# A change to a kernel

A Trainium2 kernel in Tile for eight cores. Each change is traced through the code before it is run; then its result is given, and at the end why.

## The inputs

From the reference program:

~~~python
D_MODEL = 1024
BATCH = 1
SEQ = 512
DEPTH = 4
N_MIXERS = 3
N_ATTN_LAYERS = (DEPTH + 2) // 3
N_CONV_LAYERS = (DEPTH + 1) // 3
N_POOL_LAYERS = DEPTH // 3
N_HEADS = 8
HEAD_DIM = D_MODEL // N_HEADS // 2
ROT_DIM = HEAD_DIM // 4
ROPE_THETA = 500000.0
Q_BLOCK = 128
LAMBDA_STD = 0.1
CONV_WIDTH = 31
POOL_WINDOWS = (2, 4, 8, 16)
N_POOL_GROUPS = len(POOL_WINDOWS)
POOL_GROUP = D_MODEL // N_POOL_GROUPS
D_FF = int(math.ceil(8 * D_MODEL / 3 / 256) * 256)
ALPHA = float((2 * DEPTH) ** 0.25)
BETA = float((8 * DEPTH) ** -0.25)
LN_EPS = 1e-5
kernel_name = 'hybrid_diffattn_conformer_pool_deepnorm'
_drawn_inputs = setup_float32
def setup_float32(seed: int = 0) -> dict:
    key = jax.random.key(0)
    ks = jax.random.split(key, 24)
    D = D_MODEL
    f32 = jnp.float32
    nrm = lambda k, shape, s: jax.random.normal(k, shape, f32) * s
    return {
        'x': nrm(ks[0], (BATCH, SEQ, D), 1.0),
        'attn_wqkv': nrm(ks[1], (N_ATTN_LAYERS, D, 3 * D), D ** -0.5),
        'attn_wo': nrm(ks[2], (N_ATTN_LAYERS, D, D), BETA * D ** -0.5),
        'attn_lambda': nrm(ks[3], (N_ATTN_LAYERS, 4, HEAD_DIM), LAMBDA_STD),
        'attn_subln_g': 1.0 + nrm(ks[4], (N_ATTN_LAYERS, 2 * HEAD_DIM), 0.02),
        'conv_pw1_w': nrm(ks[5], (N_CONV_LAYERS, D, 2 * D), D ** -0.5),
        'conv_pw1_b': nrm(ks[6], (N_CONV_LAYERS, 2 * D), 0.02),
        'conv_dw_w': nrm(ks[7], (N_CONV_LAYERS, CONV_WIDTH, D), CONV_WIDTH ** -0.5),
        'conv_dw_b': nrm(ks[8], (N_CONV_LAYERS, D), 0.02),
        'conv_ln_g': 1.0 + nrm(ks[9], (N_CONV_LAYERS, D), 0.02),
        'conv_ln_b': nrm(ks[10], (N_CONV_LAYERS, D), 0.02),
        'conv_pw2_w': nrm(ks[11], (N_CONV_LAYERS, D, D), BETA * D ** -0.5),
        'conv_pw2_b': nrm(ks[12], (N_CONV_LAYERS, D), 0.02),
        'pool_w': nrm(ks[13], (N_POOL_LAYERS, N_POOL_GROUPS, POOL_GROUP, POOL_GROUP), BETA * POOL_GROUP ** -0.5),
        'pool_b': nrm(ks[14], (N_POOL_LAYERS, D), 0.02),
        'pool_scale': 1.0 + nrm(ks[15], (N_POOL_LAYERS, D), 0.1),
        'ffn_w13': nrm(ks[16], (DEPTH, D, 2 * D_FF), D ** -0.5),
        'ffn_w2': nrm(ks[17], (DEPTH, D_FF, D), BETA * D_FF ** -0.5),
        'ln1_g': 1.0 + nrm(ks[18], (DEPTH, D), 0.02),
        'ln1_b': nrm(ks[19], (DEPTH, D), 0.02),
        'ln2_g': 1.0 + nrm(ks[20], (DEPTH, D), 0.02),
        'ln2_b': nrm(ks[21], (DEPTH, D), 0.02),
    }
def setup_float32(seed=0):
    import zlib
    import numpy as np
    out = dict(_drawn_inputs(seed))
    spreads = {}
    factors = {'attn_lambda': 5.94,
     'attn_subln_g': 22.256,
     'conv_pw1_b': 8.0,
     'conv_dw_b': 8.0,
     'conv_ln_g': 24.937,
     'conv_ln_b': 23.495,
     'conv_pw2_b': 4.548,
     'pool_b': 4.57,
     'pool_scale': 3.584}
    for name, (base, spread) in spreads.items():
        noise = np.random.default_rng([zlib.crc32(name.encode()), seed]).standard_normal(out[name].shape)
        drawn = base * np.exp(spread * noise) if base else spread * noise
        out[name] = __import__('jax').numpy.asarray(drawn.astype(out[name].dtype))
    for name, factor in factors.items():
        out[name] = (out[name] * factor).astype(out[name].dtype)
    return out
def setup_inputs():
    return {k: jnp.asarray(v).astype(jnp.bfloat16) for k, v in setup_float32(0).items()}
~~~

## The kernel

This version passes the check below.

~~~python
import math
import numpy as np
import ml_dtypes
import concourse.bass as bass
from concourse import mybir
G8 = [list(range(8))]
BF = mybir.dt.bfloat16
F32 = mybir.dt.float32
ALU = mybir.AluOpType
ACTF = mybir.ActivationFunctionType
AX = mybir.AxisListType
ET = mybir.EngineType
D = 1024
S = 512
HC = 352
DEPTH = 4
NT = 4
ALPHA = float((2 * DEPTH) ** 0.25)
EPS = 1e-5
R8 = ("core_a", "core_b", "hbm")
R4 = ("core_a", "core_b")
MT = [(0, 128), (128, 128), (256, 96)]
SEM = 0.15
WQ = (5.5, 7.0, 8.4)
ACT_LOAD = 1.28
ARR = 0.6
TICK = 3.41
WARM = 3060
LATE = {}
PEC = 1.0 / 1950.0
def input_shard_spec():
    return {
        "ffn_w2": (None, R8, None),
        "attn_wo": (None, R8, None),
        "conv_pw2_w": (None, R8, None),
        "conv_dw_w": (None, None, R8),
        "conv_dw_b": (None, R8),
        "conv_ln_g": (None, R8),
        "conv_ln_b": (None, R8),
        "pool_w": (None, R4, None, "hbm"),
        "pool_b": (None, R8),
        "pool_scale": (None, R8),
    }
def _tables():
    bf = ml_dtypes.bfloat16
    ident = np.eye(128, dtype=np.float32)
    qq = np.arange(128)
    mask = np.where(qq[None, :] <= qq[:, None], 0.0, -1e30).astype(np.float32)
    spread = np.zeros((128, 128), np.float32)
    spread[qq // 16, qq] = 1.0
    blk = ((qq[:, None] % 16 == qq[None, :] % 16) / 1024.0).astype(np.float32)
    inv = 500000.0 ** (-np.arange(0, 16, 2, dtype=np.float32) / np.float32(16))
    ang = np.arange(S, dtype=np.float32)[:, None] * inv[None, :].astype(np.float32)
    cos, sin = np.cos(ang).astype(np.float32), np.sin(ang).astype(np.float32)
    rope = np.concatenate([cos, cos, -sin, sin], 1).reshape(NT, 128, 32).transpose(1, 0, 2)
    pm = np.zeros((4, 3, 128, 128), np.float32)
    for g, w in enumerate((2, 4, 8, 16)):
        for to in range(128):
            for k in range(w):
                ti = to - k
                if ti >= 0:
                    pm[g, 0, ti, to] += 1.0 / min(to + 1, w)
                    pm[g, 1, ti, to] += 1.0 / w
                else:
                    pm[g, 2, 128 + ti, to] += 1.0 / w
            pm[g, 0, to, to] -= 1.0
            pm[g, 1, to, to] -= 1.0
    cb = np.concatenate([ident, mask, spread], 1).astype(bf)
    cf = np.concatenate([ident, blk, rope.reshape(128, NT * 32)], 1).astype(np.float32)
    return dict(cb=cb, cf=cf, pm=pm.astype(bf))
class Plan:
    def __init__(self, banks, late):
        self.free = {}
        self.banks = {k: [0.0] * n for k, n in banks.items()}
        self.gens = []
        self.stage = {}
        self.job = {}
        self.work = {}
        self.late = late
        self.table = None
        self.last = 0.0
    def add(self, gen):
        g = [gen, None]
        self._next(g, None)
        self.gens.append(g)
    def _next(self, g, val):
        try:
            g[1] = g[0].send(val)
        except StopIteration:
            g[1] = None
    def release(self, kind, i, t):
        self.banks[kind][i] = t + SEM
    def run(self, dry=False):
        while True:
            cand = []
            for n, g in enumerate(self.gens):
                it = g[1]
                if it is None:
                    continue
                opts, ready, prio, bank, emit = it
                if callable(ready):
                    ready = ready()
                    if ready == math.inf:
                        continue
                bi, bt = None, 0.0
                if bank:
                    fr = self.banks["F"]
                    if bank == "F":
                        bi = min(range(len(fr)), key=lambda i: fr[i])
                        bt = fr[bi]
                    else:
                        bi = sorted(range(len(fr)), key=lambda i: fr[i])[:bank]
                        bt = fr[bi[-1]]
                    if bt == math.inf:
                        continue
                best = None
                for opt in opts:
                    e, dur = opt[0], opt[1]
                    tab = opt[2] if len(opt) > 2 else None
                    if e == "A" and self.table is None:
                        dur += ACT_LOAD
                    elif tab and tab != self.table:
                        dur += ACT_LOAD
                    dur *= 0.7 if e == 'P' else 1.0
                    st = max(self.free.get(e, 0.0), ready, bt)
                    if e == "PE" and self.work.get(int(st / TICK) - 1, 0.0) < WARM:
                        dur *= 1.62
                    c = (st + (0 if len(opts) == 1 else dur * 0.5), st, e, dur, tab)
                    if best is None or c < best:
                        best = c
                late = self.late.get((n, self.stage.get(n, 0)), 0.0)
                cand.append((best, (prio + late, self.job.get(n, 0.0), ready, n), g, bank, bi, emit))
            if not cand:
                assert all(g[1] is None for g in self.gens), "plan is stuck"
                return
            first = min(cand, key=lambda c: (c[0][1], c[1]))
            lim = first[0][1] + self.late.get("window", 0.0)
            same = [c for c in cand if c[0][2] == first[0][2] and c[0][1] <= lim]
            (_, st, e, dur, tab), (_, _, _, n), g, bank, bi, emit = min(same, key=lambda c: c[1])
            end = st + dur
            self.free[e] = end
            self.last = max(self.last, end)
            if e == "PE":
                k = int(st / TICK)
                slow = 1.62 if self.work.get(k - 1, 0.0) < WARM else 1.0
                self.work[k] = self.work.get(k, 0.0) + dur / slow / PEC
            if e == "A":
                self.table = tab or self.table or "exp"
            if bank:
                for i in ([bi] if bank == "F" else bi):
                    self.banks["F"][i] = math.inf
            res = None
            if not dry:
                res = emit(e, bi) if bank else emit(e)
            self._next(g, (end + (0.05 if e == "PE" else 0.0), bi, res))
def kernel(tc, ins, outs):
    nc = tc.nc
    out = outs[0]
    pid = nc.partition_id()
    tabs = {k: nc.inline_tensor(v, name="tab_" + k) for k, v in _tables().items()}
    V, A, PE, POOL = nc.vector, nc.scalar, nc.tensor, nc.gpsimd
    NB = 8
    plan = Plan({"F": NB}, LATE)
    def cp(e, o, i):
        if e == "V":
            V.tensor_copy(o, i)
        elif e == "A":
            A.copy(o, i)
        else:
            POOL.tensor_copy(o, i)
    with (
        tc.sbuf_pool(name="w", bufs=1) as wp,
        tc.psum_pool(name="ps", bufs=1) as pp_,
    ):
        bankF = [pp_.tile([128, 512], F32, name=f"bk{i}") for i in range(NB)]
        bankH = [b[:].bitcast(BF) for b in bankF]
        tiles = {}
        def T(name, shape, dtype):
            if name not in tiles:
                tiles[name] = wp.tile(shape, dtype, name=name)
            return tiles[name]
        cb = T("cb", [128, 384], BF)
        cf = T("cf", [128, 256 + NT * 32], F32)
        ident, maskb, spread = cb[:, 0:128], cb[:, 128:256], cb[0:8, 256:384]
        identf, blk = cf[:, 0:128], cf[:, 128:256]
        rope = cf[:, 256:].rearrange("p (t c) -> p t c", t=NT)
        xin = [T(f"sb{t}", [128, 8, 128], BF)[:].rearrange("p q f -> p (q f)") for t in range(NT)]
        xb4 = T("xb4", [128, NT, 128], BF)
        xb = [xb4[:, t, :] for t in range(NT)]
        wqkv = [T(f"wqkv{j}", [128, 8, 3, 128], BF) for j in range(2)]
        wo = [T(f"wo{j}", [128, 1024], BF) for j in range(2)]
        w13 = [T(f"w13_{l}", [128, 8, 2, HC], BF) for l in range(4)]
        w2 = [T(f"w2_{l}", [128, 3, 1024], BF) for l in range(4)]
        pw1 = T("pw1", [128, 8, 2, 128], BF)
        pw2 = T("pw2", [128, 1024], BF)
        lam = T("lam", [128, 2, 4, 64], BF)
        rows = T("rows", [38, 128], BF)
        lnr = T("lnr", [8, 17, 128], BF)
        plw = T("plw", [128, 2, 128], BF)
        plb = T("plb", [128, 128], BF)
        pls = T("pls", [128, 128], BF)
        pm = T("pm", [128, 3, 128], BF)
        XT = [T(f"XT{t}", [128, 8, 128], BF) for t in range(NT)]
        RB = [T(f"RB{t}", [128, 8, 128], BF) for t in range(NT)]
        PR = [T(f"PR{t}", [128, 128], BF) for t in range(NT)]
        FIN = [XT[t][:].rearrange("f q p -> f (q p)") for t in range(NT)]
        STR = [T(f"STR{t}", [128, 8, 2], F32) for t in range(NT)]
        kT = [T(f"kT{j}", [128, 512], BF) for j in range(2)]
        vS = [T(f"vS{j}", [128, NT, 128], BF) for j in range(2)]
        hcv = T("hcv", [128, 30 + 512], BF)
        diag = T("diag", [128, 31, 128], BF)
        ones_b = T("ones_b", [128, 1], BF)
        epsr = T("epsr", [128, 4], F32)
        avg_b = T("avg_b", [128, 1], BF)
        ones_f = T("ones_f", [128, 128], F32)
        mhalf = T("mhalf", [128, 1], F32)
        V.memset(ones_b[:], 1.0)
        V.memset(epsr[:], 0.0)
        V.memset(epsr[:, 1:2], EPS)
        V.memset(epsr[:, 3:4], EPS / 8)
        V.memset(avg_b[:], 1.0 / D)
        V.memset(ones_f[:], 1.0)
        V.memset(mhalf[:], -0.5)
        V.memset(hcv[:, 0:30], 0.0)
        last_pe = [None]
        def mm(o, lhsT, rhs, start, stop, **kw):
            last_pe[0] = PE.matmul(o, lhsT, rhs, start=start, stop=stop, **kw)
        def tr(o, i, idn=None):
            last_pe[0] = PE.transpose(o, i, ident if idn is None else idn)
        SY, SC = nc.sync, nc.scalar
        SC.dma_start(out=cb[:], in_=tabs["cb"][:])
        SY.dma_start(out=xin[0], in_=ins["x"][0, 0:128, :])
        wqsrc = [ins["attn_wqkv"][j].rearrange("(t p) (s h c) -> p t s h c", p=128, s=3, h=8) for j in range(2)]
        def ld_wq(j, s, k0=0, kn=8):
            return SY.dma_start(out=wqkv[j][:, k0:k0 + kn, s, :],
                                in_=wqsrc[j][:, k0:k0 + kn, s, bass.ds(pid, 1), :].rearrange("p t h c -> p t (h c)"))
        for s in range(3):
            ld_wq(0, s)
        SY.dma_start(out=cf[:], in_=tabs["cf"][:])
        SY.dma_start(out=xin[1], in_=ins["x"][0, 128:256, :])
        SY.dma_start(out=lam[:], in_=ins["attn_lambda"][:].unsqueeze(0).to_broadcast([128, 2, 4, 64]))
        for t in (2, 3):
            SY.dma_start(out=xin[t], in_=ins["x"][0, t * 128:(t + 1) * 128, :])
        PD = nc.gpsimd
        PD.dma_start(out=rows[36:38], in_=ins["attn_subln_g"][:])
        PD.dma_start(out=rows[0:31], in_=ins["conv_dw_w"][0])
        PD.dma_start(out=rows[31:32], in_=ins["conv_dw_b"][:])
        PD.dma_start(out=rows[32:33], in_=ins["conv_ln_g"][:])
        PD.dma_start(out=rows[33:34], in_=ins["conv_ln_b"][:])
        PD.dma_start(out=rows[34:36], in_=ins["conv_pw1_b"].rearrange("l (s r c) -> r (l s) c", s=2, r=8)[bass.ds(pid, 1)].rearrange("r s c -> (r s) c"))
        for i, nm in enumerate(("ln1_g", "ln1_b", "ln2_g", "ln2_b")):
            PD.dma_start(out=lnr[:, i:16:4], in_=ins[nm].rearrange("l (q f) -> q l f", q=8))
        PD.dma_start(out=lnr[:, 16:17], in_=ins["conv_pw2_b"].rearrange("l (q f) -> q l f", q=8))
        xv = ins["x"][0].rearrange("(t s p) (q f) -> s q p t f", t=NT, s=8, p=16, q=8)
        for q in range(8):
            SY.dma_start(out=xb4[q * 16:(q + 1) * 16], in_=xv[bass.ds(pid, 1), q].rearrange("s p t f -> (s p) t f"))
        w13src = [ins["ffn_w13"][l].rearrange("(t p) (s r c) -> p t s r c", p=128, s=2, r=8) for l in range(4)]
        p1src = ins["conv_pw1_w"][0].rearrange("(t p) (s r c) -> p t s r c", p=128, s=2, r=8)
        def pieces():
            for l in range(4):
                if l in (0, 3):
                    j = l // 3
                    if j:
                        for s in range(3):
                            for k0 in range(0, 8, 2):
                                yield 0.37, 0.6, lambda j=j, s=s, k0=k0: ld_wq(j, s, k0, 2)
                    yield 0.76, 0.3, lambda j=j: SY.dma_start(out=wo[j][:], in_=ins["attn_wo"][j])
                if l == 1:
                    for k0 in range(0, 8, 2):
                        for s in range(2):
                            yield 0.37, 0.6, lambda k0=k0, s=s: SY.dma_start(
                                out=pw1[:, k0:k0 + 2, s, :],
                                in_=p1src[:, k0:k0 + 2, s, bass.ds(pid, 1), :].rearrange("p t r c -> p t (r c)"))
                    yield 0.76, 1.0, lambda: SY.dma_start(out=pw2[:], in_=ins["conv_pw2_w"][0])
                if l == 2:
                    yield 0.4, 1.0, lambda: SY.dma_start(out=plw[:], in_=ins["pool_w"][0, 0].rearrange("(t p) f -> p t f", p=128))
                    yield 0.1, 0.4, lambda: SY.dma_start(out=plb[:], in_=ins["pool_b"][:].to_broadcast([128, 128]))
                    yield 0.1, 0.4, lambda: SY.dma_start(out=pls[:], in_=ins["pool_scale"][:].to_broadcast([128, 128]))
                    yield 0.5, 0.6, lambda: SY.dma_start(out=pm[:], in_=tabs["pm"][bass.ds(pid // 2, 1)].rearrange("r c i o -> i (r c) o"))
                gap = 0.2 if l == 0 else 0.6
                for k0 in range(0, 8, 2):
                    for s in range(2):
                        yield 0.55, gap, lambda l=l, k0=k0, s=s: SY.dma_start(
                            out=w13[l][:, k0:k0 + 2, s, :],
                            in_=w13src[l][:, k0:k0 + 2, s, bass.ds(pid, 1), :].rearrange("p t r c -> p t (r c)"))
                for i in range(2):
                    yield 0.8, gap, lambda l=l, i=i: SY.dma_start(out=w2[l][:, i], in_=ins["ffn_w2"][l, i * 128:(i + 1) * 128])
                yield 0.6, gap, lambda l=l: SY.dma_start(out=w2[l][0:96, 2], in_=ins["ffn_w2"][l, 256:352])
        def weights():
            at = 11.0
            for dur, gap, fn in pieces():
                def emit(e, fn=fn):
                    d = fn()
                    if last_pe[0] is not None:
                        tc.add_manual_dep(d.ins, last_pe[0].ins.name,
                                          mybir.DependencyInfo(mybir.DependencyClass.Sync, mybir.DependencyReason.DATA),
                                          reason="paced load")
                    return d
                end, _, _ = yield ([("DMA", dur)], at, 2, None, emit)
                at = end + gap
        rowsT = T("rowsT", [128, 38], F32)
        hbg = T("hbg", [128, 1], F32)
        nlam = T("nlam", [128, 2], F32)
        sg = T("sg", [128, 2], F32)
        lnp = T("lnp", [128, 17, 128], BF)
        G1, B1, G2, B2 = (lnp[:, i:16:4] for i in range(4))
        pb2 = lnp[:, 16]
        dwb, cg, cbeta, b1a = (rowsT[:, c:c + 1] for c in (31, 32, 33, 34))
        avail = {}
        def need(r, *names):
            return lambda: max([r] + [avail.get(n, math.inf) for n in names])
        def setup():
            lprod = T("lprod", [128, 2, 2, 64], F32)
            lsum = T("lsum", [128, 2, 2], F32)
            lexp = T("lexp", [128, 2, 2], F32)
            lv = lam[:].rearrange("p l (a b) d -> p l a b d", b=2)
            def e1(e):
                for j in range(2):
                    V.tensor_tensor(out=lprod[:, j], in0=lv[:, j, :, 0, :], in1=lv[:, j, :, 1, :], op=ALU.mult)
                V.tensor_reduce(out=lsum[:], in_=lprod[:], axis=AX.X, op=ALU.add)
                A.activation(lexp[:], lsum[:], ACTF.Exp)
                for j, i in ((0, 0), (1, 3)):
                    li = 0.8 - 0.6 * math.exp(-0.3 * i)
                    V.tensor_scalar(out=nlam[:, j:j + 1], in0=lexp[:, j, 1:2], scalar1=lexp[:, j, 0:1], scalar2=-li, op0=ALU.subtract, op1=ALU.add)
            end, _, _ = yield ([("V", 1.5)], 11.5, 0, None, e1)
            avail["nlam"] = end + SEM
            def e2(e, b):
                tr(bankH[b][:, 0:38], rows[:], ident[0:38, 0:38])
            end, b, _ = yield ([("PE", 0.14)], 10.0, 0, "F", e2)
            def e3(e):
                V.tensor_copy(rowsT[:], bankH[b][:, 0:38])
                V.tensor_scalar(out=hbg[:], in0=rowsT[:, 35:36], scalar1=0.5, scalar2=None, op0=ALU.mult)
                for j, i in ((0, 0), (1, 3)):
                    li = 0.8 - 0.6 * math.exp(-0.3 * i)
                    V.tensor_scalar(out=sg[:, j:j + 1], in0=rowsT[:, 36 + j:37 + j], scalar1=1.0 - li, scalar2=None, op0=ALU.mult)
            end, _, _ = yield ([("V", 0.44)], end + SEM, 0, None, e3)
            plan.release("F", b, end)
            avail["rows"] = end + SEM
            dwt = T("dwt", [128, 31], F32)
            def e6(e):
                V.tensor_scalar(out=dwt[:], in0=rowsT[:, 0:31], scalar1=0.5, scalar2=None, op0=ALU.mult)
            end, _, _ = yield ([("V", 0.1)], end + 0.06, 1, None, e6)
            avail["dwt"] = end + SEM
        def diags():
            for k in range(31):
                def e7(e, k=k):
                    POOL.tensor_scalar(out=diag[:, k, :], in0=ident, scalar1=dwt_()[:, k:k + 1], scalar2=None, op0=ALU.mult)
                end, _, _ = yield ([("P", 0.57)], need(0.0, "dwt"), 3, None, e7)
            avail["diag"] = end + SEM
        def dwt_():
            return tiles["dwt"]
        def norms():
            for i in (0, 1, 4, 2, 3):
                n = 512 if i < 4 else 128
                rdy = (16.0, 34.0, 70.0, 105.0, 36.0)[i]
                def e4(e, bi, i=i, n=n):
                    mm(bankF[bi][:, 0:n], spread, lnr[:, 4 * i:4 * i + n // 128].rearrange("q l f -> q (l f)"), True, True)
                end, b, _ = yield ([("PE", n * PEC)], rdy, 3, "F", e4)
                def e5(e, b=b, i=i, n=n):
                    cp(e, lnp[:, 4 * i:4 * i + n // 128].rearrange("p l f -> p (l f)"), bankF[b][:, 0:n])
                end, _, _ = yield ([("V", 0.6), ("A", 0.48)], end + SEM, 1, None, e5)
                plan.release("F", b, end)
                avail[f"ln{i}"] = end + SEM
        allb = XT + RB + PR + STR
        engines = {ET.PE, ET.Activation, ET.DVE, ET.Pool, ET.SP}
        with tc.collective(replica_groups=G8, shared_outs=[t[:] for t in allb], sems=68) as cx:
            sems = list(cx.sems)
            def xfer(dst, src, ready, dma, **kw):
                def e1(e):
                    s = sems.pop(0)
                    inc = cx.remote_dma_broadcast_einops(dst, src, remote_sem=s, **kw)
                    cx.wait_inc(s, inc, acquire=[dst])
                end, _, _ = yield ([("P", 0.08)], ready + SEM, 0, None, e1)
                end, _, _ = yield ([("DMA", dma)], end + 0.4, 0, None, lambda e: None)
                return end + ARR
            def to_xt(src, t, ready):
                def e1(e, b):
                    tr(bankH[b][:, 0:128], src)
                end, b, _ = yield ([("PE", 0.07)], ready + SEM, 0, "F", e1)
                sx = T(f"sx{t}", [128, 128], BF)
                def e2(e):
                    cp(e, sx[:], bankH[b][:, 0:128])
                end, _, _ = yield ([("V", 0.13), ("A", 0.16)], end + SEM, 0, None, e2)
                plan.release("F", b, end)
                return (yield from xfer(XT[t][:], sx[:].rearrange("f (q p) -> f q p", q=8), end, 0.73,
                                        repeat="R f q p -> S f q (R p)"))
            def first_xt(t):
                rdy = (3.2, 9.8, 11.0, 11.8)[t]
                def e1(e, b):
                    for k in range(8):
                        tr(bankH[b][:, k * 128:(k + 1) * 128], xin[t][:, k * 128:(k + 1) * 128])
                end, b, _ = yield ([("PE", 8 * 0.07)], rdy, 0, "F", e1)
                def e2(e):
                    V.tensor_copy(XT[t][:].rearrange("f q p -> f (q p)"), bankH[b][:])
                end, _, _ = yield ([("V", 0.62)], end + SEM, 0, None, e2)
                plan.release("F", b, end)
                return end
            def project(t, ready, lhs, w_of, nk, scale=None, sready=0.0):
                sb = T(f"sb{t}", [128, 8, 128], BF)
                sbf = sb[:].rearrange("p q f -> p (q f)")
                done = []
                bs = []
                for hf in range(2):
                    def e1(e, b, hf=hf):
                        for m in range(nk):
                            mm(bankF[b][:], lhs(m), w_of(m)[:, hf * 512:(hf + 1) * 512], m == 0, m == nk - 1)
                    end, b, _ = yield ([("PE", nk * 512 * PEC)], ready + SEM, 1, "F", e1)
                    bs.append((end, b))
                for hf in range(2):
                    end, b = bs[hf]
                    def e2(e, b=b, hf=hf):
                        if scale is None:
                            cp(e, sbf[:, hf * 512:(hf + 1) * 512], bankF[b][:])
                        elif e == "V":
                            V.tensor_scalar(out=sbf[:, hf * 512:(hf + 1) * 512], in0=bankF[b][:], scalar1=scale, scalar2=None, op0=ALU.mult)
                        else:
                            A.mul(sbf[:, hf * 512:(hf + 1) * 512], bankF[b][:], scale)
                    end, _, _ = yield ([("V", 0.6), ("A", 0.48)], max(end, sready) + SEM, 0, None, e2)
                    plan.release("F", b, end)
                    done.append(end)
                return (yield from xfer(RB[t][:], sb[:], max(done), 0.73, rearrange="R (S p) q f -> S (q p) R f"))
            def add_up(t, ready):
                rb = RB[t]
                t1 = T(f"t1_{t}", [128, 4, 128], BF)
                t2 = T(f"t2_{t}", [128, 2, 128], BF)
                def e1(e):
                    V.tensor_tensor(out=t1[:], in0=rb[:, 0:4], in1=rb[:, 4:8], op=ALU.add)
                end, _, _ = yield ([("V", 0.34)], ready, 0, None, e1)
                def e2(e):
                    V.tensor_tensor(out=t2[:], in0=t1[:, 0:2], in1=t1[:, 2:4], op=ALU.add)
                end, _, _ = yield ([("V", 0.2)], end + 0.06, 0, None, e2)
                return end, [t2[:, 0], t2[:, 1]]
            def layer_norm(t, l, ready, terms, G, B, extra=None):
                lns = [f"ln{l}"]
                st = T(f"st{t}", [128, 2], F32)
                z = T(f"z{t}", [128, 128], F32)
                cur, sc = xb[t], ALPHA
                seq = ([extra] if extra is not None else []) + terms
                for i, tm in enumerate(seq):
                    last = i == len(seq) - 1
                    o = z if last else T(f"z{i}_{t}", [128, 128], F32)
                    def e1(e, o=o, cur=cur, sc=sc, tm=tm, last=last):
                        V.scalar_tensor_tensor(out=o[:], in0=cur, scalar=sc, in1=tm, op0=ALU.mult, op1=ALU.add,
                                               accum_out=st[:, 0:1] if last else None)
                    end, _, _ = yield ([("V", 0.2)], need(ready + 0.06, *(["ln4"] if tm is extra else [])), 0, None, e1)
                    ready = end
                    cur, sc = o[:], 1.0
                def e2(e):
                    sq = T(f"sq{t}", [128, 128], BF)
                    A.activation(sq[:], z[:], ACTF.Square, accum_out=st[:, 1:2])
                me = T(f"me{t}", [128, 2], F32)
                end, _, _ = yield ([("A", 0.29)], ready + SEM, 0, None, e2)
                def e3(e, b):
                    mm(bankF[b][:, 0:2], blk, st[:], True, True)
                end, b, _ = yield ([("PE", 0.1)], end + SEM, 0, "F", e3)
                v = T(f"v_{t}", [128, 1], F32)
                rs = T(f"rs_{t}", [128, 1], F32)
                y = T(f"y_{t}", [128, 128], F32)
                def e5(e):
                    V.tensor_tensor(out=me[:], in0=bankF[b][:, 0:2], in1=epsr[:, 0:2], op=ALU.add)
                    V.scalar_tensor_tensor(out=v[:], in0=me[:, 0:1], scalar=me[:, 0:1], in1=me[:, 1:2],
                                           op0=ALU.mult, op1=ALU.subtract, reverse1=True)
                end5, _, _ = yield ([("V", 0.27)], end + SEM, 0, None, e5)
                plan.release("F", b, end5 - 0.13)
                def e6(e):
                    POOL.tensor_tensor(out=rs[:], in0=v[:], in1=mhalf[:], op=ALU.pow)
                end6, _, _ = yield ([("P", 0.5)], end5 + SEM, 0, None, e6)
                def e7(e):
                    V.scalar_tensor_tensor(out=y[:], in0=z[:], scalar=me[:, 0:1], in1=G, op0=ALU.subtract, op1=ALU.mult)
                end7, _, _ = yield ([("V", 0.27)], need(end5, *lns), 0, None, e7)
                def e8(e):
                    V.scalar_tensor_tensor(out=xb[t], in0=y[:], scalar=rs[:], in1=B, op0=ALU.mult, op1=ALU.add)
                end, _, _ = yield ([("V", 0.27)], max(end6, end7) + SEM, 0, None, e8)
                return end
            def ffn(t, l, ready):
                hid = T(f"hid{t}", [128, 3, 128], BF)
                sl = T(f"sl{t}", [128, 3, 128], BF)
                sb = T(f"sb{t}", [128, 8, 128], BF)
                sbf = sb[:].rearrange("p q f -> p (q f)")
                bk = []
                pk = []
                def up(mi, rdy):
                    c0, cn = MT[mi]
                    def mms(s):
                        for k in range(8):
                            mm(bankF[bk[mi % 2]][0:cn, s * 128:(s + 1) * 128], w13[l][:, k, s, c0:c0 + cn], XT[t][:, k, :], k == 0, k == 7)
                    def e1(e, b=None):
                        if b:
                            bk.extend(b)
                        mms(0)
                    _, b, _ = yield ([("PE", 1024 * PEC)], rdy, 1, 2 if mi == 0 else None, e1)
                    if mi == 0:
                        pk.extend(b)
                    def e1b(e):
                        mms(1)
                    end, _, _ = yield ([("PE", 1024 * PEC)], ready, 1, None, e1b)
                    return end
                def gate(mi, end):
                    cn = MT[mi][1]
                    def e2(e):
                        A.activation(sl[0:cn, mi], bankF[bk[mi % 2]][0:cn, 0:128], ACTF.Silu)
                    end, _, _ = yield ([("A", 0.16, "silu")], end + SEM, 0, None, e2)
                    def e3(e):
                        V.tensor_tensor(out=hid[0:cn, mi], in0=sl[0:cn, mi], in1=bankF[bk[mi % 2]][0:cn, 128:256], op=ALU.mult)
                    end, _, _ = yield ([("V", 0.2)], end + SEM, 0, None, e3)
                    return end
                def down(hf, ms, end):
                    def e1(e):
                        for m in ms:
                            cn = MT[m][1]
                            mm(bankF[bk[1 - hf]][:], hid[0:cn, m], w2[l][0:cn, m, hf * 512:(hf + 1) * 512], m == 0, m == 2)
                    end, _, _ = yield ([("PE", len(ms) * 512 * PEC)], end + SEM, 1, None, e1)
                    return end
                def out_(hf, end):
                    def e2(e):
                        cp(e, sbf[:, hf * 512:(hf + 1) * 512], bankF[bk[1 - hf]][:])
                    end, _, _ = yield ([("V", 0.6), ("A", 0.48)], end + SEM, 0, None, e2)
                    plan.release("F", pk[1 - hf], end)
                    return end
                u = yield from up(0, ready)
                u1 = yield from up(1, ready)
                h0 = yield from gate(0, u)
                u = yield from up(2, h0 + SEM)
                h1 = yield from gate(1, u1)
                yield from down(0, (0, 1), h1)
                h2 = yield from gate(2, u)
                d0 = yield from down(0, (2,), h2)
                d1 = yield from down(1, (0, 1, 2), h2)
                o0 = yield from out_(0, d0)
                o1 = yield from out_(1, d1)
                return (yield from xfer(RB[t][:], sb[:], max(o0, o1), 0.73, rearrange="R (S p) q f -> S (q p) R f"))
            def attention(t, j, ready):
                nk = (t + 1) * 128
                qb = []
                for sidx in range(3):
                    def e1(e, b=None, sidx=sidx):
                        o = bankF[qb[0]][:, sidx * 128:(sidx + 1) * 128] if sidx < 2 else bankF[qb[1]][:, 0:128]
                        for k in range(8):
                            mm(o, XT[t][:, k, :], wqkv[j][:, k, sidx, :], k == 0, k == 7)
                    if sidx == 0:
                        def e0(e, b):
                            qb.extend(b)
                            e1(e)
                    end, b, _ = yield ([("PE", 1024 * PEC)], max(ready, WQ[sidx] if j == 0 else 0.0), 1, 2 if sidx == 0 else None, e1 if sidx else e0)
                    if sidx == 0:
                        b2 = b
                    if sidx == 1:
                        endqk = end
                qk = T(f"qk{t}", [128, 4, 64], BF)
                qr = T(f"qr{t}", [128, 4, 16], F32)
                m1 = T(f"m1_{t}", [128, 4, 16], F32)
                mr = T(f"mr_{t}", [128, 4, 16], F32)
                def e2(e):
                    cp(e, qr[:], bankF[qb[0]][:, 0:256].rearrange("p (g d) -> p g d", g=4)[:, :, 0:16])
                    cp(e, qk[:, :, 16:64], bankF[qb[0]][:, 0:256].rearrange("p (g d) -> p g d", g=4)[:, :, 16:64])
                enda, _, _ = yield ([("A", 0.32), ("V", 0.4)], endqk + SEM, 0, None, e2)
                plan.release("F", b2[0], enda)
                def e3(e):
                    V.tensor_tensor(out=m1[:], in0=qr[:], in1=rope[:, t, 0:16].unsqueeze(1).to_broadcast([128, 4, 16]), op=ALU.mult)
                    V.tensor_tensor(out=mr[:, :, 0:8], in0=qr[:, :, 8:16], in1=rope[:, t, 16:24].unsqueeze(1).to_broadcast([128, 4, 8]), op=ALU.mult)
                    V.tensor_tensor(out=mr[:, :, 8:16], in0=qr[:, :, 0:8], in1=rope[:, t, 24:32].unsqueeze(1).to_broadcast([128, 4, 8]), op=ALU.mult)
                    V.tensor_tensor(out=qk[:, :, 0:16], in0=m1[:], in1=mr[:], op=ALU.add)
                endv, _, _ = yield ([("V", 0.5)], enda + SEM, 0, None, e3)
                def e3b(e):
                    cp(e, vS[j][:, t, :], bankF[qb[1]][:, 0:128])
                endvs, _, _ = yield ([("A", 0.16), ("V", 0.2)], end + SEM, 0, None, e3b)
                plan.release("F", b2[1], endvs)
                def e4(e, b):
                    qf = qk[:].rearrange("p g d -> p (g d)")
                    tr(bankH[b][:, 0:128], qf[:, 0:128])
                    tr(bankH[b][:, 128:256], qf[:, 128:256])
                end, b, _ = yield ([("PE", 0.14)], max(enda, endv) + SEM, 0, "F", e4)
                qT = T(f"qT{t}", [128, 128], BF)
                def e5(e):
                    if e == "V":
                        V.tensor_scalar(out=qT[:], in0=bankH[b][:, 0:128], scalar1=0.125, scalar2=None, op0=ALU.mult)
                    else:
                        A.mul(qT[:], bankH[b][:, 0:128], 0.125)
                    cp(e, kT[j][:, t * 128:nk], bankH[b][:, 128:256])
                end, _, _ = yield ([("V", 0.26), ("A", 0.32)], end + SEM, 0, None, e5)
                plan.release("F", b, end)
                avail[f"kv{j}_{t}"] = max(end, endvs) + SEM
                kvs = [f"kv{j}_{i}" for i in range(t)]
                pp = T(f"pp{t}", [128, 2, 512], BF)
                nm = T(f"nm{t}", [128, 2], F32)
                sm = T(f"sm{t}", [128, 2], F32)
                sb = []
                for m in range(2):
                    r = slice(64 * m, 64 * m + 64)
                    def e6(e, b, m=m, r=r):
                        mm(bankF[b][:, t * 128:nk], ident, maskb, True, False, skip_group_check=True)
                        mm(bankF[b][:, t * 128:nk], qT[r], kT[j][r, t * 128:nk], False, True, skip_group_check=True)
                        if t:
                            mm(bankF[b][:, 0:t * 128], qT[r], kT[j][r, 0:t * 128], True, True, skip_group_check=True)
                    end, b, _ = yield ([("PE", (nk + 128) * PEC)], need(end + SEM if m == 0 else end, *kvs), 0, "F", e6)
                    sb.append((end, b))
                ends = []
                for m in range(2):
                    end, b = sb[m]
                    def e7(e, b=b, m=m):
                        V.reduce_max(nm[:, m:m + 1], bankF[b][:, 0:nk], axis=AX.X, negate=True)
                    end, _, _ = yield ([("V", 0.07 + nk / 960)], end + SEM, 0, None, e7)
                    def e8(e, b=b, m=m):
                        A.activation(pp[:, m, 0:nk], bankF[b][:, 0:nk], ACTF.Exp, bias=nm[:, m:m + 1], scale=1.0, accum_out=sm[:, m:m + 1])
                    end, _, _ = yield ([("A", 0.24 + nk / 1200, "exp")], end + SEM, 0, None, e8)
                    plan.release("F", b, end)
                    ends.append(end)
                rc = T(f"rc{t}", [128, 1], F32)
                c1 = T(f"c1_{t}", [128, 1], F32)
                es = T(f"es{t}", [128, 1], F32)
                dg = T(f"dg{t}", [128, 128], BF)
                def e9(e):
                    V.reciprocal(rc[:], sm[:, 1:2])
                    V.scalar_tensor_tensor(out=c1[:], in0=sm[:, 0:1], scalar=rc[:], in1=nlam[:, j:j + 1], op0=ALU.mult, op1=ALU.mult)
                    V.tensor_scalar(out=dg[:], in0=ident, scalar1=c1[:], scalar2=None, op0=ALU.mult)
                    V.tensor_scalar(out=es[:], in0=sm[:, 0:1], scalar1=sm[:, 0:1], scalar2=EPS, op0=ALU.mult, op1=ALU.mult)
                end, _, _ = yield ([("V", 0.66)], need(max(ends) + SEM, "nlam"), 0, None, e9)
                end -= 0.1
                def e10(e, b):
                    for kb in range(t + 1):
                        o = bankF[b][:, kb * 128:(kb + 1) * 128]
                        mm(o, pp[:, 0, kb * 128:(kb + 1) * 128], ident, True, False)
                        mm(o, pp[:, 1, kb * 128:(kb + 1) * 128], dg[:], False, True)
                end, b, _ = yield ([("PE", 2 * nk * PEC)], end + SEM, 0, "F", e10)
                aT = T(f"aT{t}", [128, 4, 128], BF)
                def e11(e):
                    cp(e, aT[:, 0:t + 1].rearrange("p a b -> p (a b)"), bankF[b][:, 0:nk])
                end, _, _ = yield ([("V", 0.1 + nk / 960), ("A", 0.1 + nk / 1200)], end + SEM, 0, None, e11)
                plan.release("F", b, end)
                def e12(e, b):
                    for kb in range(t + 1):
                        mm(bankF[b][:, 0:128], vS[j][:, kb, :], aT[:, kb], kb == 0, kb == t)
                end, b, _ = yield ([("PE", nk * PEC)], end + SEM, 0, "F", e12)
                v = T(f"v_{t}", [128, 1], F32)
                rs = T(f"rs_{t}", [128, 1], F32)
                oT = T(f"oT{t}", [128, 128], BF)
                sq = T(f"sq{t}", [128, 128], BF)
                def e18(e):
                    V.tensor_scalar(out=oT[:], in0=bankF[b][:, 0:128], scalar1=sg[:, j:j + 1], scalar2=None, op0=ALU.mult)
                endo, _, _ = yield ([("V", 0.26)], need(end + SEM, "rows"), 0, None, e18)
                def e13(e):
                    A.activation(sq[:], bankF[b][:, 0:128], ACTF.Square)
                ends_, _, _ = yield ([("A", 0.16)], endo + SEM, 0, None, e13)
                plan.release("F", b, max(ends_, endo))
                def e14(e, b):
                    mm(bankF[b][:, 0:1], sq[:], ones_b[:], True, True)
                end, b, _ = yield ([("PE", 0.06)], ends_ + SEM, 0, "F", e14)
                def e15(e):
                    V.tensor_scalar(out=v[:], in0=bankF[b][:, 0:1], scalar1=1.0 / 128, scalar2=es[:], op0=ALU.mult, op1=ALU.add)
                end, _, _ = yield ([("V", 0.13)], end + SEM, 0, None, e15)
                plan.release("F", b, end)
                def e16(e):
                    POOL.tensor_tensor(out=rs[:], in0=v[:], in1=mhalf[:], op=ALU.pow)
                end, _, _ = yield ([("P", 0.5)], end + SEM, 0, None, e16)
                return (yield from project(t, endo, lambda m: oT[:], lambda m: wo[j], 1, scale=rs[:], sready=end))
            def conv(t, ready):
                bb = [None]
                for s in (1, 0):
                    def e1(e, b=None, s=s):
                        if s:
                            bb[:] = b
                        for k in range(8):
                            mm(bankF[bb[s]][:, 0:128], pw1[:, k, s, :], XT[t][:, k, :], k == 0, k == 7)
                    end, b_, _ = yield ([("PE", 1024 * PEC)], ready, 1, 2 if s else None, e1)
                    if s:
                        b, endg = b_, end
                th = T(f"th{t}", [128, 128], F32)
                t1 = T(f"th1_{t}", [128, 128], F32)
                def e2(e):
                    A.activation(th[:], bankF[bb[1]][:, 0:128], ACTF.Tanh, bias=hbg[:], scale=0.5)
                enda, _, _ = yield ([("A", 0.25)], need(endg + SEM, "rows"), 0, None, e2)
                plan.release("F", b[1], enda)
                def e3(e):
                    POOL.tensor_scalar(out=t1[:], in0=th[:], scalar1=1.0, scalar2=None, op0=ALU.add)
                endv, _, _ = yield ([("P", 0.4)], enda + SEM, 0, None, e3)
                o0 = 30 + t * 128
                def e4(e):
                    V.scalar_tensor_tensor(out=hcv[:, o0:o0 + 128], in0=bankF[bb[0]][:, 0:128], scalar=b1a, in1=t1[:], op0=ALU.add, op1=ALU.mult)
                end, _, _ = yield ([("V", 0.26)], max(end, endv) + SEM, 0, None, e4)
                plan.release("F", b[0], end)
                avail[f"hcv{t}"] = end + SEM
                r0 = need(end + SEM, "diag", *([f"hcv{t - 1}"] if t else []))
                for c in range(4):
                    ks = range(c * 8, min(31, c * 8 + 8))
                    def e5(e, b=None, ks=ks):
                        if b is not None:
                            bb[0] = b
                        for k in ks:
                            mm(bankF[bb[0]][:, 0:128], diag[:, k], hcv[:, t * 128 + k:t * 128 + k + 128], k == 0, k == 30)
                    end, b_, _ = yield ([("PE", len(ks) * 128 * PEC)], r0, 1, "F" if c == 0 else None, e5)
                    if c == 0:
                        b = b_
                c2 = T(f"c2_{t}", [128, 2, 128], BF)
                def e6(e):
                    A.activation(c2[:, 0], bankF[b][:, 0:128], ACTF.Identity, bias=dwb)
                    A.activation(c2[:, 1], bankF[b][:, 0:128], ACTF.Square, bias=dwb)
                end, _, _ = yield ([("A", 0.5)], end + SEM, 0, None, e6)
                plan.release("F", b, end)
                def e7t(e, b):
                    tr(bankH[b][:, 0:128], c2[:, 0])
                endt, bt_, _ = yield ([("PE", 0.07)], end + SEM, 0, "F", e7t)
                def e7(e, b):
                    for s in range(2):
                        mm(bankF[b][:, s:s + 1], c2[:, s], avg_b[:], True, True)
                end, b, _ = yield ([("PE", 0.08)], end + SEM, 0, "F", e7)
                st = T(f"cst{t}", [128, 2], F32)
                def e8(e):
                    V.tensor_tensor(out=st[:], in0=bankF[b][:, 0:2], in1=epsr[:, 2:4], op=ALU.add)
                end, _, _ = yield ([("V", 0.13)], end + SEM, 0, None, e8)
                plan.release("F", b, end)
                end = yield from xfer(STR[t][:], st[:], end, 0.05, repeat="R p f -> S p R f")
                tot = T(f"tot{t}", [128, 2], F32)
                v = T(f"v_{t}", [128, 1], F32)
                rs = T(f"rs_{t}", [128, 1], F32)
                y = T(f"yc{t}", [128, 128], BF)
                ac = T(f"ac{t}", [128, 128], BF)
                def e9(e):
                    V.tensor_reduce(out=tot[:], in_=STR[t][:].rearrange("p r f -> p f r"), axis=AX.X, op=ALU.add)
                    V.scalar_tensor_tensor(out=v[:], in0=tot[:, 0:1], scalar=tot[:, 0:1], in1=tot[:, 1:2],
                                           op0=ALU.mult, op1=ALU.subtract, reverse1=True)
                end, _, _ = yield ([("V", 0.28)], end, 0, None, e9)
                def e10(e):
                    POOL.tensor_tensor(out=rs[:], in0=v[:], in1=mhalf[:], op=ALU.pow)
                end, _, _ = yield ([("P", 0.5)], end + SEM, 0, None, e10)
                def e11(e):
                    V.tensor_scalar(out=y[:], in0=bankH[bt_][:, 0:128], scalar1=tot[:, 0:1], scalar2=rs[:], op0=ALU.subtract, op1=ALU.mult)
                end, _, _ = yield ([("V", 0.32)], end + SEM, 0, None, e11)
                def e12(e):
                    tr(bankH[bt_][:, 128:256], y[:])
                end, _, _ = yield ([("PE", 0.07)], end + SEM, 0, None, e12)
                def e14(e):
                    A.activation(ac[:], bankH[bt_][:, 128:256], ACTF.Silu, bias=cbeta, scale=cg)
                end, _, _ = yield ([("A", 0.3, "silu")], end + SEM, 0, None, e14)
                plan.release("F", bt_, end)
                return (yield from project(t, end, lambda m: ac[:], lambda m: pw2, 1))
            def pool(t, ready):
                xs = T(f"xs{t}", [128, 2, 128], BF)
                xw = T(f"xw{t}", [128, 128], BF)
                def e1(e):
                    V.tensor_copy(xs[:], XT[t][:, bass.ds((pid // 2) * 2, 2), :])
                end, _, _ = yield ([("V", 0.25)], ready, 0, None, e1)
                def e2(e, b):
                    for h in range(2):
                        mm(bankF[b][:, 0:128], xs[:, h], plw[:, h], h == 0, h == 1)
                end, b, _ = yield ([("PE", 0.14)], end + SEM, 0, "F", e2)
                def e3(e):
                    cp(e, xw[:], bankF[b][:, 0:128])
                end, _, _ = yield ([("V", 0.2), ("A", 0.18)], end + SEM, 0, None, e3)
                plan.release("F", b, end)
                avail[f"xw{t}"] = end + SEM
                def e4(e, b):
                    mm(bankF[b][:, 0:128], pm[:, 1 if t else 0], xw[:], True, t == 0)
                    if t:
                        mm(bankF[b][:, 0:128], pm[:, 2], tiles[f"xw{t - 1}"][:], False, True)
                end, b, _ = yield ([("PE", 0.14)], need(end + SEM, *([f"xw{t - 1}"] if t else [])), 0, "F", e4)
                y = T(f"y_{t}", [128, 128], F32)
                yo = T(f"yo{t}", [128, 128], BF)
                def e5(e):
                    V.tensor_tensor(out=y[:], in0=bankF[b][:, 0:128], in1=plb[:], op=ALU.add)
                    V.tensor_tensor(out=yo[:], in0=y[:], in1=pls[:], op=ALU.mult)
                end, _, _ = yield ([("V", 0.5)], end + SEM, 0, None, e5)
                plan.release("F", b, end)
                end = yield from xfer(PR[t][:], yo[:], end, 0.1, rearrange="R (S p) f -> S (R p) f")
                return end
            def chunk(t):
                end = yield from first_xt(t)
                for l in range(4):
                    plan.stage[t] = 2 * l
                    plan.job[t] = end
                    extra = None
                    if l in (0, 3):
                        end = yield from attention(t, l // 3, end)
                        end, terms = yield from add_up(t, end)
                    elif l == 1:
                        end = yield from conv(t, end)
                        end, terms = yield from add_up(t, end)
                        extra = pb2
                    else:
                        end = yield from pool(t, end)
                        terms = [PR[t][:]]
                    end = yield from layer_norm(t, l, end, terms, G1[:, l], B1[:, l], extra)
                    end = yield from to_xt(xb[t], t, end)
                    plan.stage[t] = 2 * l + 1
                    plan.job[t] = end
                    end = yield from ffn(t, l, end)
                    end, terms = yield from add_up(t, end)
                    end = yield from layer_norm(t, l, end, terms, G2[:, l], B2[:, l])
                    if l < 3:
                        end = yield from to_xt(xb[t], t, end)
                    else:
                        end = yield from xfer(FIN[t], xb[t], end, 0.73, repeat="R (q p) f -> S (R p) (q f)", sizes={"q": 8, "p": 16})
                        def e1(e):
                            SY.dma_start(out=out[0, t * 128:(t + 1) * 128, :], in_=FIN[t])
                        yield ([("DMA", 0.76)], end, 0, None, e1)
            with tc.manual_schedule(engines=engines):
                for t in range(NT):
                    plan.add(chunk(t))
                plan.add(setup())
                plan.add(norms())
                plan.add(diags())
                plan.add(weights())
                plan.run()
~~~

## The check

Each version is built for the chip and then run in the instruction-level simulator with its race detector on. The run must end, and the outputs must be finite and agree with the reference within bounds. A version can fail by a data race, a semaphore race, a deadlock, NaN or inf, wrong values, a read of memory that it has not written, or a refusal by the build. The simulator fills memory that was never written with NaN and refuses most reads of bytes that still belong to an earlier tile. Tile gives a tile its slot at its first write; tiles of one tag take their slots in the order in which the code first writes them, while other ready work may be reordered; a deadlock over slots is found when the kernel is built.

## Change 1, to the kernel above

~~~diff
--- before.py
+++ after.py
@@ -121,7 +121,6 @@
                         dur += ACT_LOAD
                     elif tab and tab != self.table:
                         dur += ACT_LOAD
-                    dur *= 0.7 if e == 'P' else 1.0
                     st = max(self.free.get(e, 0.0), ready, bt)
                     if e == "PE" and self.work.get(int(st / TICK) - 1, 0.0) < WARM:
                         dur *= 1.62
@@ -159,7 +158,7 @@
     pid = nc.partition_id()
     tabs = {k: nc.inline_tensor(v, name="tab_" + k) for k, v in _tables().items()}
     V, A, PE, POOL = nc.vector, nc.scalar, nc.tensor, nc.gpsimd
-    NB = 8
+    NB = 16
     plan = Plan({"F": NB}, LATE)
     def cp(e, o, i):
         if e == "V":
~~~

### Trace

1. The diff, hunk by hunk.
 - Hunk 1 deletes `dur *= 0.7 if e == 'P' else 1.0` in `Plan.run`. It alters the modelled duration of "P" items, so the order in which emits are called. No buffer, shape or semaphore is named.
 - Hunk 2 sets `NB = 16` in place of 8. It touches `Plan({"F": NB}, LATE)`, the list `bankF = [pp_.tile([128, 512], F32, name=f"bk{i}") for i in range(NB)]`, and `bankH`, one bitcast per tile.

2. Hunk 1: can a new order break a data dependence? Each generator yields its next item only after the previous emit, so order inside a chunk is fixed. Across generators the reads include `nlam`, `rowsT`, `lnp`, `diag`, `kT`/`vS`, `hcv` and `xw`. Each is guarded by `need(...)`, which returns `math.inf` until the producer's emit has run and set `avail[...]`. In `run`, `if ready == math.inf: continue` skips the item. For example, `diags` waits for "dwt" and conv waits for "diag". The guard is on emission and not on the modelled number, so for these reads a longer P duration cannot put a reader ahead of its writer in the program.

3. The emission of the weight loads in `weights()` is guarded only by modelled times, for instance `at = 11.0`. Could a matmul on `w13[0]` be emitted before its load? The P times change from 0.7 × 0.08 to 0.08 for transfers and from 0.35 to 0.5 for pow. Chunks therefore get later in the plan, while the DMA items hold their own "DMA" resource. `xfer` also uses that resource, so loads shift only a little, and the first ffn lies after an attention, a transfer and a layer norm. This hunk leans toward later use, so the suspicion is weak.

4. Semaphores: `sems=68`. Transfers per chunk: attention layers 0 and 3 use project, to_xt, ffn and to_xt or FIN, which is 4 each. Conv uses STR, project, to_xt, ffn and to_xt, which is 5. Pool uses PR, to_xt, ffn and to_xt, which is 4. The sum is 4+5+4+4 = 17, and 17 × 4 = 68. Neither hunk changes this count. The plan is deterministic Python, the same on every core, so `sems.pop(0)` gives equal pairings.

5. Hunk 2: the PSUM space. One tile is `[128, 512]` F32, which is 512 × 4 = 2048 bytes per partition, one full bank. The Trainium skill (PSUM — Partial Sum Buffer) gives 8 banks of 2 KiB per partition, 16 KiB in all. With NB = 16 the need is 16 × 2048 = 32768 bytes against 16384.

6. Do the 16 tiles share slots? The pool is `tc.psum_pool(name="ps", bufs=1)`. Each call passes `name=f"bk{i}"` and no tag. The names differ, bk0 to bk15. The same form is used by `T`, where `wp.tile(shape, dtype, name=name)` in a bufs=1 pool holds dozens of tiles of different shapes at once, such as `w13_0` to `w13_3`, all live to the end. So each name is its own tag with its own slot, and the pool needs 16 banks.

7. Could a slot never be demanded, because a tile gets it only at its first write? The planner picks `bi = min(range(len(fr)), key=lambda i: fr[i])`. At the start all entries are 0.0, so it takes index 0. A released bank carries `t + SEM`, above 0.0, so an unused bank always beats a used one. First trip: bank 0 for `first_xt(0)`. Its release is positive, so the next pick is bank 1, and then 2. Two-bank requests take `sorted(...)[:bank]`, again the zeros. Last trip: attention takes about 8 picks per chunk (2 for q/k/v, then e4, two scores, e10, e12 and e14) and project takes 2 more. With four chunks, all 16 are touched within layer 0. All sixteen tiles are written.

8. Would slots be recycled, with bk8 taking bk0's bank once bk0 is finished? That requires bk0 to be released. The list `bankF` is kept and bk0 is picked again once its release time is lowest, through `ffn` and later layers. Its last accessor is therefore late in the kernel. Distinct tags in this pool also own distinct ranges, so the pool's size is the sum of its tags: 32 KiB against 16 KiB. Either view ends in the build: an allocation that does not fit, or, if slots were handed out lazily, an unsatisfiable wait for bk8. The sum over tags is fixed before any scheduling, so the space refusal is met first.

9. Remaining place: `bankH = [b[:].bitcast(BF) for b in bankF]` only views the tiles, with 1024 bf16 in 2048 bytes, legal per tile. SBUF is not changed by either hunk.

10. Weighing: hunk 1 reshuffles emission, with the cross-generator reads listed in step 2 closed by `need`. Hunk 2 asks for twice the physical PSUM in a bufs=1 pool of distinct names, on every schedule. The forecast is a refusal by the build for lack of PSUM space. A slot deadlock found at build is the smaller alternative.

Verdict before the run: the build refuses it (chance of passing: 2 in 100).

### Result

The version was refused by the build.

~~~text
ValueError: Not enough space for pool "ps" with 32 kb per partition, max_allocated=0 in MemoryType.PSUM. There was 8 banks left
Pool allocated at kernel.py:172
~~~

## Why change 1 failed

Another version passed the same check. Against the failing version:

~~~diff
--- before.py
+++ after.py
@@ -25,7 +25,7 @@
 ACT_LOAD = 1.28
 ARR = 0.6
 TICK = 3.41
-WARM = 3060
+WARM = 0
 LATE = {}
 PEC = 1.0 / 1950.0
 def input_shard_spec():
@@ -158,7 +158,7 @@
     pid = nc.partition_id()
     tabs = {k: nc.inline_tensor(v, name="tab_" + k) for k, v in _tables().items()}
     V, A, PE, POOL = nc.vector, nc.scalar, nc.tensor, nc.gpsimd
-    NB = 16
+    NB = 8
     plan = Plan({"F": NB}, LATE)
     def cp(e, o, i):
         if e == "V":
~~~

`NB = 16` sizes `bankF = [pp_.tile([128, 512], F32, name=f"bk{i}") for i in range(NB)]`. Each tile takes 512 × 4 = 2048 bytes per partition, one whole PSUM bank. The pool is `tc.psum_pool(name="ps", bufs=1)` and every tile has its own name, so no two share a slot. Sixteen tiles need 16 × 2 KiB = 32 KiB, which is the "32 kb per partition" of the message. The Trainium skill's page on PSUM gives 8 banks of 2 KiB, 16 KiB per partition, and the message agrees: "There was 8 banks left" with `max_allocated=0`, so nothing else had taken PSUM and this pool alone is too large.

The deciding rule, that a pool must fit in the 8 banks, comes from the message and the skill page.

`NB = 8` in the repair brings the need to 8 × 2 KiB = 16 KiB, an exact fit, and cures the fault. The deleted P factor and the repair's `WARM = 0` alter only the planner's modelled durations, and through them what it picks, the order of emission among them. Neither changes the pool's size, so neither has a part in this refusal or its cure.

On a chip. The build refuses this version, so no program exists and nothing reaches a chip.

The trace in hindsight. Steps 5 and 6 decided it: 32768 bytes against 16384, with one slot per name. Step 6's aside that `w13_0` to `w13_3` are "all live to the end" is false: `w13_0` is last read in layer 0's `ffn`. The step's conclusion rests on the separate names and not on that lifetime. Step 7 holds by the code: an unused bank at 0.0 is always picked before a released one, and attention makes 8 picks per chunk. The message reports the pool's size, so the cause does not need that step. The result settles step 8's doubt between a space refusal and a slot deadlock: space, as ranked. Step 3 closed on "the suspicion is weak" and left it open; the passing version also lacks the P factor and passed, which shows that the deletion did no harm under its `WARM = 0` and eight banks. With the original `WARM` and eight banks it is not run.

To carry over. When a change raises the number of separately named PSUM tiles in a bufs=1 pool, multiply the count by the banks per tile and compare with the 8 banks per partition before tracing any scheduling.
